# A change to a kernel

A Trainium2 kernel in raw Bass. Each change is traced through the code before it is run; then its result is given, and at the end why.

## The inputs

From the reference program:

~~~python
D_MODEL = 1024
BATCH = 1
SEQ = 128
DEPTH = 1
DEC_BATCH = 1
DEC_SEQ = 1024
PAST_LEN = 128
GRID_W = 64
CHUNK = 128
EPS = 1e-6
SSD_HEADS = 8
SSD_HEADDIM = 64
SSD_WIDTH = SSD_HEADS * SSD_HEADDIM
SSD_GROUPS = 2
SSD_STATE = 128
SSD_CONV = 5
XBC_DIM = SSD_WIDTH + 2 * SSD_GROUPS * SSD_STATE
RET_HEADS = 8
RET_KDIM = 64
RET_VDIM = 64
RET_QK_WIDTH = RET_HEADS * RET_KDIM
RET_V_WIDTH = RET_HEADS * RET_VDIM
ROPE_BASE = 10000.0
MIX_WIDTH = SSD_WIDTH + RET_V_WIDTH
PROJ_WIDTH = SSD_WIDTH + XBC_DIM + 2 * SSD_HEADS + 2 * RET_QK_WIDTH + 2 * RET_V_WIDTH
PEER_HEADS = 8
PEER_NKEYS = 128
PEER_EXPERTS = PEER_NKEYS * PEER_NKEYS
PEER_QDIM = 256
PEER_HALF = PEER_QDIM // 2
PEER_TOPK = 16
PEER_BLOCK = 128
kernel_name = 'hybrid_ssd_retention_peer_diffusion_step'
~~~

The reference program's inputs, by name, type and shape:

~~~text
x_prompt: float32 [1, 128, 1024]
x_sample: float32 [1, 1024, 1024]
state_ssd_fwd: float32 [1, 1, 8, 64, 128]
state_ssd_bwd: float32 [1, 1, 8, 64, 128]
state_ret_fwd: float32 [1, 1, 8, 64, 64]
state_ret_bwd: float32 [1, 1, 8, 64, 64]
c: float32 [1, 1024]
c_ctx: float32 [1024]
w_mod: float32 [1, 1024, 6144]
b_mod: float32 [1, 6144]
ln1_w: float32 [1, 1024]
w_in: float32 [1, 1024, 3600]
conv_w: float32 [1, 5, 1024]
conv_b: float32 [1, 1024]
dt_bias_f: float32 [1, 8]
dt_bias_b: float32 [1, 8]
a_log_f: float32 [1, 8]
a_log_b: float32 [1, 8]
d_skip: float32 [1, 8]
ssm_norm_w: float32 [1, 512]
ret_logit_f: float32 [1, 8]
ret_logit_b: float32 [1, 8]
ret_gn_w: float32 [1, 512]
ret_gn_b: float32 [1, 512]
w_out: float32 [1, 1024, 1024]
ln2_w: float32 [1, 1024]
peer_wq: float32 [1, 1024, 2048]
peer_keys: float32 [1, 8, 2, 128, 128]
peer_u: float32 [1, 16384, 1024]
peer_v: float32 [1, 16384, 1024]
lnf_w: float32 [1024]
~~~

## The kernel

This version passes the check below. Parts that the changes do not touch are left out, as marked.

~~~python
from contextlib import ExitStack
import numpy as np
import concourse.bass as bass
from concourse import mybir
F32 = mybir.dt.float32
F32R = mybir.dt.float32r
U32 = mybir.dt.uint32
ALU = mybir.AluOpType
ACT = mybir.ActivationFunctionType
AXX = mybir.AxisListType.X
UPTO = 99
P = 128
D = 1024
KD = D // P
NT = 9
T = NT * P
GT = 3
DENSE = NT - GT
TE = DENSE * P
HEADS = 8
HD = 64
W_ = HEADS * HD
# ... lines 23 to 29 left out
NKEY = 128
TOPK = 16
NSEL = HEADS * TOPK
NEG = -1e30
LOW = -3.0e38
class Chain:
    def __init__(self, eng, sem):
        self.eng, self.sem, self.base, self.n, self.per = eng, sem, 0, 0, None
# ... lines 38 to 44 left out
        self.base, self.n = n * self.per, 0
    def link(self, ins):
        ins.then_inc(self.sem, 1)
        self.n += 1
        self.eng.wait_ge(self.sem, self.base + self.n)
# ... lines 50 to 54 left out
def clear_sems(nc, sems):
    nums = sorted(s.num for s in sems)
    with nc.Block() as block:
        @block.gpsimd
        def _(pool):
            first = nums[0]
            for a, b in zip(nums, nums[1:] + [None]):
                if b != a + 1:
                    pool.sem_clear(range(first, a + 1))
                    first = b
def bcast_rows(row, n=P):
    return bass.AP(tensor=row.tensor, offset=row.offset, ap=[[0, n]] + list(row.ap)[-1:])
def modulation(nc, g):
    GW = 512
    NG = 2 * D // GW
    BLK = GW // P
    TG = 384
    with ExitStack() as ctx:
        sb = lambda n, s, d=F32: ctx.enter_context(nc.sbuf_tensor(n, s, d))
        sems = []
        sem = lambda n: new_sem(nc, ctx, n, sems)
# ... lines 76 to 89 stand in the diff
        def _(sp):
            def weights(n):
                sp.dma_start(wm[n][:], wv[:, :, n * GW:(n + 1) * GW]).then_inc(w_loaded[n], 16)
# ... lines 93 to 107 left out
        def _(act):
            act.wait_ge(first_in, 16)
            act.activation(cs[:], cT[:], ACT.Silu).then_inc(silu_done, 1)
            for k in range(KD):
# ... lines 112 to 148 stand in the diff
            own.link(dve.memset(one[:], 1.0 / D))
            for k in range(1, KD):
                dve.wait_ge(squared, k + 1)
                own.link(dve.tensor_tensor(sq[:, 0], sq[:, 0], sq[:, k], ALU.add))
            dve.sem_inc(summed, 1)
            dve.wait_ge(means_done, 1)
            own.link(dve.tensor_scalar(rs[:], means, EPS, None, ALU.add))
            dve.sem_inc(ms_ready, 1)
            dve.wait_ge(root_done, 1)
            dve.reciprocal(rs[:], rs[:]).then_inc(rs_ready, 1)
# ... lines 159 to 167 left out
            dve.wait_ge(cols_done, 1)
            dve.wait_ge(small, 48)
            own.link(dve.tensor_tensor(mod[:].rearrange("p v k s -> p (v k s)"), cols, bcol[:].rearrange("p v k s -> p (v k s)"), ALU.add))
            dve.tensor_copy(g.shift[:, 0], mod[:, 0])
            own.link(dve.scalar_tensor_tensor(g.gain[:, 0], mod[:, 1], 1.0, lnc[:], ALU.add, ALU.mult))
def twin(nc, ctx, name, shape):
    off = nc.sbuf_base
# ... lines 175 to 180 stand in the diff
    LAT = P + 2 * PAD
    TG = 384
    NB = XBC // P
    NQ = 3
    NG = TC // TW
    with ExitStack() as ctx:
        sb = lambda n, s, d=F32: ctx.enter_context(nc.sbuf_tensor(n, s, d))
        sems = []
        sem = lambda n: new_sem(nc, ctx, f"pi_{n}", sems)
# ... lines 190 to 192 left out
        acc = [sb(f"acc{i}", [P, WID - 2 * PAD]) for i in range(2)]
# ... lines 194 to 203 left out
        tile_done, tile_copied, group_done = sem("tile"), sem("tilecopied"), sem("group")
        st_stored = [sem(f"st{i}") for i in range(NQ)]
        wv, tv = (w.rearrange("(k p) n -> p k n", p=P) for w in (g.w_xbc, g.w_tok))
        wm, cb2 = [sb(f"wmr{i}", [P, D]) for i in range(2)], sb("cboth", [P, 2, D])
# ... lines 208 to 277 left out
        def _(pe):
            with pe.Fori(0, NB // 2) as i:
                for s in range(2):
                    pe.wait_ge(wx_lo_ready, i * 2 + s + 1)
                    pe.wait_ge(banks_free, i * 2 + s + 1)
                    for q in range(T // TG):
                        cols = slice(q * TG, (q + 1) * TG)
# ... lines 285 to 291 left out
            def group(grp, s):
                pe.wait_ge(wt_lo_ready, grp + 1)
                for t in range(NT):
                    rows = slice(t * P, (t + 1) * P)
                    if not (isinstance(grp, int) and grp * NT + t < NQ):
                        pe.wait_ge(tile_copied, grp * NT + (t - NQ + 1))
                    for k in range(KD):
                        for m, (h, w) in enumerate(((h_hi, wt_hi), (h_hi, wt_lo), (g.hT_lo, wt_hi))):
                            mm = pe.matmul(g.ps[t % NQ][:, 0:TW], h[:, k, rows], w[s][:, k, :],
                                           start=(k == 0 and m == 0), stop=(k == KD - 1 and m == 2))
                    mm.then_inc(tile_done, 1)
                pe.wait_ge(tile_done, grp * NT + NT)
                pe.sem_inc(group_done, 1)
# ... lines 305 to 311 left out
        def _(act):
# ... lines 313 to 324 left out
            def high(q):
                cols = slice(q * TG, (q + 1) * TG)
# ... lines 327 to 368 left out
            def group(grp, tiles):
                for t in tiles:
                    act.wait_ge(tile_done, grp * NT + t + 1)
                    act.wait_ge(st_stored[t % NQ], grp * (16 * NT // NQ) + (t // NQ) * 16 + 16)
                    act.activation(st[t % NQ][:], g.ps[t % NQ][:, 0:TW], ACT.Copy).then_inc(tile_copied, 1)
# ... lines 374 to 382 left out
        def _(dve):
# ... lines 384 to 399 left out
            for q in range(T // TG):
                cols = slice(q * TG, (q + 1) * TG)
# ... lines 402 to 449 left out
def decay_terms(nc, g):
    with ExitStack() as ctx:
        sb = lambda n, s, d=F32: ctx.enter_context(nc.sbuf_tensor(n, s, d))
        sems = []
        sem = lambda n: new_sem(nc, ctx, f"dc_{n}", sems)
# ... lines 455 to 460 left out
        loaded, x_ready, u_ready, w_ready, l_ready, a_ready = (sem(n) for n in ("ld", "x", "u", "w", "l", "a"))
# ... lines 462 to 555 left out
    mm = pe.matmul(bank[:], g.eye[:], g.mask[:, q // 2], start=True, stop=False, skip_group_check=True)
    for h in range(4):
        mm = pe.matmul(bank[:, h * P:(h + 1) * P], g.cum[:, r, 4 * q + h:4 * q + h + 1].broadcast_to([P, P]), g.ident[:],
                       start=False, stop=(h == 3), skip_group_check=True)
    return mm
def heads_bcast(ap):
    return ap.unsqueeze(2).broadcast_to([ap.shape[0], HEADS, HD])
# ... lines 563 to 567 left out
def chunk_terms(nc, g):
    QK, V = slice(0, 2 * W_), 2 * W_
    with ExitStack() as ctx:
        sb = lambda n, s, d=F32: ctx.enter_context(nc.sbuf_tensor(n, s, d))
        sems = []
        sem = lambda n: new_sem(nc, ctx, f"ch_{n}", sems)
# ... lines 574 to 582 left out
        small, zeroed, loaded = g.ch_small, sem("zeroed"), g.ch_loaded
# ... lines 584 to 588 left out
        h8 = lambda ap: ap.rearrange("p (h d) -> p h d", h=HEADS)
        row8 = lambda tt, t, d: tt[:, t, 8 * d:8 * d + 8].unsqueeze(2).broadcast_to([P, HEADS, HD])
# ... lines 591 to 665 left out
        def _(dve):
# ... lines 667 to 670 left out
            def turn(n):
                t, s = ORDER[n], n % 2
                dve.wait_ge(loaded[n % 3], 32 * (n // 3 + 1))
                qk = tk[n % 3][:, QK]
                v4 = lambda ap, i: ap.rearrange("p (h f i c) -> p h f i c", f=2, i=2, c=16)[:, :, :, i, :]
                sin = rope[:, t, 64:96].rearrange("p (f c) -> p f c", f=2).unsqueeze(1).broadcast_to([P, 16, 2, 16])
                dve.tensor_tensor(rp[:].rearrange("p (h c) -> p h c", c=HD), qk.rearrange("p (h c) -> p h c", c=HD),
                                  rope[:, t, 0:64].unsqueeze(1).broadcast_to([P, 16, HD]), ALU.mult)
                dve.tensor_tensor(v4(rt[:], 0), v4(qk, 1), sin, ALU.mult)
                link(dve.tensor_tensor(v4(rt[:], 1), v4(qk, 0), sin, ALU.mult))
                if n >= 2:
                    dve.wait_ge(fw_done, n - 1)
                dve.tensor_tensor(v4(rot[s][:], 0), v4(rp[:], 0), v4(rt[:], 0), ALU.subtract)
                link(dve.tensor_tensor(v4(rot[s][:], 1), v4(rp[:], 1), v4(rt[:], 1), ALU.add))
                dve.sem_inc(rot_ready, 1)
# ... lines 686 to 723 left out
        def _(pe):
# ... lines 725 to 748 left out
            for n in range(NT):
# ... lines 750 to 763 left out
                def states(xw, vw, x_bank, r_bank):
                    for gr in range(2):
                        cols = slice(gr * 256, (gr + 1) * 256)
                        pe.matmul(g.ps[x_bank][:, cols], xB[s][:, W_ + gr * P:W_ + (gr + 1) * P], xw[:, cols], start=True, stop=True)
                    for h in range(HEADS):
                        cols = slice(h * HD, (h + 1) * HD)
# ... lines 770 to 779 left out
                for h in range(HEADS):
                    cols = slice(h * HD, (h + 1) * HD)
                    mm = pe.matmul(g.ps[2][:, cols], dec[:, h, :], xB[s][:, cols], start=True, stop=True)
                mm.then_inc(y_done, 1)
                for h in range(HEADS):
                    cols = slice(h * HD, (h + 1) * HD)
                    mm = pe.matmul(g.ps[3][:, cols], Mr[:, h, :], tk[n % 3][:, V + h * HD:V + (h + 1) * HD], start=True, stop=True)
                mm.then_inc(r_done, 1)
def mix_tokens(nc, g):
    with ExitStack() as ctx:
        sb = lambda n, s, d=F32: ctx.enter_context(nc.sbuf_tensor(n, s, d))
        pair = lambda n, s: [sb(f"{n}{i}", s) for i in range(2)]
        sems = []
        sem = lambda n: new_sem(nc, ctx, f"mx_{n}", sems)
# ... lines 794 to 799 stand in the diff
        ycat, yT = pair("ycat", [P, 2 * W_]), sb("yT", [P, KD, P])
# ... lines 801 to 808 stand in the diff
         out_done, mixed, states_out, chain, zeroed, mixchain) = (
            sem(n) for n in ("srcopied", "inter", "interread", "state", "gates", "scales", "ms", "root", "ycat", "yTd", "yTr",
                             "outd", "mixed", "so", "chain", "zeroed", "mixchain"))
        h8 = lambda ap: ap.rearrange("p (h d) -> p h d", h=HEADS)
        row8 = lambda tt, t, d: tt[:, t, 8 * d:8 * d + 8].unsqueeze(2).broadcast_to([P, HEADS, HD])
# ... lines 814 to 816 left out
        def _(sp):
            def load(n):
                s, rows = n % 2, slice(n * P, (n + 1) * P)
                for dst, src in ((rec[s][:], g.rec_d[rows, :]), (cfr[s][:], g.cfr_d[n]), (qT[s][:], g.q_d[n]),
                                 (c_in[s][:], g.xbc_d[6 * P:, :].rearrange("(c p) t -> p c t", p=P)[:, :, rows]),
                                 (zg[s][:, 0:W_], g.tok_d[rows, 0:W_]), (zg[s][:, W_:], g.tok_d[rows, 4 * W_:5 * W_])):
                    sp.dma_start(dst, src).then_inc(loaded[s], 16)
            def load_x(n):
                if n >= 2:
                    sp.wait_ge(x_stored[n % 2], 16 * (n // 2))
# ... lines 827 to 832 stand in the diff
            load(1)
            load_x(0)
            load_x(1)
            for n in range(NT):
                if n == 0:
# ... lines 838 to 846 stand in the diff
                if n == 1:
                    sp.wait_ge(mixed, 1)
# ... lines 849 to 854 stand in the diff
        def _(pool):
            for n in range(NT):
# ... lines 857 to 863 stand in the diff
                else:
                    pool.wait_ge(gn_in, 32)
# ... lines 866 to 868 left out
        def _(act):
            def gates(n):
                s = n % 2
                act.wait_ge(loaded[s], 96 * (n // 2 + 1))
                act.activation(zg[s][:], zg[s][:], ACT.Silu).then_inc(gates_ready, 1)
            def store(n):
                act.wait_ge(mixed, n + 1)
                act.dma_start(g.x1_d[n * P:(n + 1) * P, :], xt[n % 2][:]).then_inc(x_stored[n % 2], 16)
# ... lines 877 to 879 left out
            def normed(n, banks, many):
                act.wait_ge(turned, n + 1)
                for k in range(many):
# ... lines 883 to 888 stand in the diff
            gates(1)
            for n in range(NT):
                act.wait_ge(ms_ready, n + 1)
                cols = 10 if n >= 2 else 9
                act.activation(st[:, 0:cols], st[:, 0:cols], ACT.Sqrt).then_inc(root_done, 1)
# ... lines 894 to 913 left out
        def _(dve):
            own = Chain(dve, chain)
            link = own.link
            link(dve.memset(sf[0][:], 0.0))
            link(dve.memset(sr[0][:, :, 0, :], 0.0))
            dve.sem_inc(zeroed, 1)
            def states(n):
# ... lines 921 to 931 stand in the diff
            def chain_of(n):
                s = n % 2
                y, r = rec[s][:, 0:W_], rec[s][:, W_:2 * W_]
                dve.wait_ge(inter_done, n + 1)
                dve.tensor_tensor(h8(t1[:]), h8(g.ps[0][:]), row8(g.EC, n, 0), ALU.mult)
                link(dve.tensor_tensor(h8(t2[:]), h8(g.ps[1][:]), row8(g.EC, n, 1), ALU.mult))
# ... lines 938 to 960 left out
                cols = 10 if n >= 2 else 9
# ... lines 962 to 964 left out
                if n == 0:
                    dve.wait_ge(nw_in, 16)
# ... lines 967 to 974 left out
            def mix(n):
# ... lines 976 to 978 left out
                dve.wait_ge(g1_in, 16 * min(n + 1, 2))
# ... lines 980 to 1009 left out
        def _(pe):
            def inter(n):
                s, b = n % 2, 0 if n == 0 else n + 1
                pe.wait_ge(loaded[s], 96 * (n // 2 + 1))
                pe.wait_ge(sr_copied, n + 1)
# ... lines 1015 to 1032 stand in the diff
                for k in range(KD):
                    mm = pe.transpose(g.ps[banks + k // 4][:, (k % 4) * P:(k % 4 + 1) * P], gained[:, k, :], g.ident[:])
                mm.then_inc(turned, 1)
            inter(0)
            for n in range(NT):
# ... lines 1038 to 1048 left out
                else:
                    pe.wait_ge(wo_in, 16)
# ... lines 1051 to 1073 left out
def score_lists(nc, g):
    CH = ((0, GT * P), (GT * P, GT * P + TE // 2), (GT * P + TE // 2, T))
    f = lambda ap: ap.bitcast(F32)
    with ExitStack() as ctx:
        sb = lambda n, s, d=F32: ctx.enter_context(nc.sbuf_tensor(n, s, d))
        sems = []
        sem = lambda n: new_sem(nc, ctx, f"sl_{n}", sems)
# ... lines 1081 to 1106 left out
        def _(act):
# ... lines 1108 to 1117 left out
            for k in range(KD):
                few, many = halves(k)
# ... lines 1120 to 1141 left out
        def _(pool):
# ... lines 1143 to 1145 left out
            for e in range(2):
                pool.wait_ge(g.u_hi_ready, e + 1)
                pool.tensor_tensor(g.u_lo[e][:], g.uw[e][:], f(g.u_hi[e][:]), ALU.subtract).then_inc(g.u_lo_ready, 1)
        @block.vector
        def _(dve):
            own = Chain(dve, chain)
            for k in range(KD):
                few, many = halves(k)
                dve.wait_ge(h_hi_ready, k + 1)
                dve.tensor_tensor(hg_lo[:, k, :], few, f(hg_hi[:, k, :]), ALU.subtract)
                dve.tensor_tensor(g.h_lo[:, k, :], many, f(g.h_hi[:, k, :]), ALU.subtract).then_inc(h_lo_ready, 1)
# ... lines 1157 to 1162 left out
        def _(pe):
# ... lines 1164 to 1194 left out
            for q in range(GT):
                for i in range(2):
                    for k in range(4):
# ... lines 1198 to 1208 stand in the diff
CHUNKS = TE // CT
HALF = TE // 2
def slots_between(n, a, b, e):
    done = lambda x: n * min(max(x - a, 0), b - a) // (b - a)
    return range(done(e), done(e + 1))
def u_rows_by(e):
    return U1 + (GT * NSEL - U1) * min(max(e + 1 - H1, 0), H2 - H1) // (H2 - H1)
# ... lines 1216 to 1222 left out
def hidden_and_gates(nc, g):
# ... lines 1224 to 1226 left out
    with ExitStack() as ctx:
        sb = lambda n, s, d=F32: ctx.enter_context(nc.sbuf_tensor(n, s, d))
        sems = []
        sem = lambda n: new_sem(nc, ctx, f"hg_{n}", sems)
        psem = lambda n, k=2: [sem(f"{n}{i}") for i in range(k)]
        pair = lambda n, s, d=F32: [sb(f"{n}{i}", s, d) for i in range(2)]
        uw, u_hi, u_lo = g.uw, g.u_hi, g.u_lo
# ... lines 1234 to 1240 left out
        top = g.big[:, 9472:9600].rearrange("p (h k) -> p h k", h=HEADS)
        pos = g.big[:, 9600:9728].bitcast(U32)
        idx = g.big[:, 9728:9728 + 2 * T].rearrange("p (t s k) -> p t s k", s=2, k=NSEL)
        topv = g.big[:, 9728 + 2 * T:9728 + 3 * T].rearrange("p (t k) -> p t k", t=NT)
        den = g.big[:, 9728 + 3 * T:9728 + 3 * T + NT * HEADS]
        first = g.big[:, 13312:13312 + GT * NSEL].rearrange("p (q k) -> p q k", q=GT)
        out = [g.big[:, i * P * CT:(i + 1) * P * CT] for i in range(2)]
        one, two = ([g.hT[:, 2 * i + s, 0:G * P].rearrange("p (g c) -> p g c", c=P) for s in range(R)] for i in range(2))
# ... lines 1249 to 1254 stand in the diff
        chain = sem("chain")
        i16 = iota[:, 0:TOPK].unsqueeze(1).broadcast_to([P, NSEL, TOPK])
        spread = lambda s: placef[:, :, s, :].unsqueeze(2).broadcast_to([P, HEADS, TOPK, TOPK])
# ... lines 1258 to 1260 left out
        def _(sp):
            sp.dma_start(iota[:], g.iota_d).then_inc(small, 16)
            sp.sem_inc(so_stored[0], 16)
            sp.sem_inc(so_stored[1], 16)
# ... lines 1265 to 1283 stand in the diff
        def _(act):
            def split_u(e, s, j):
                act.wait_ge(u_loaded[s], j * 16 + 16)
                act.activation(u_hi[s][:], uw[s][:], ACT.Copy).then_inc(u_hi_ready, 1)
            def gelu_half(e, s, b):
                act.wait_ge(s_done, e * 2 + b + 1)
                act.wait_ge(so_stored[b], e * 16 + 16)
# ... lines 1291 to 1298 left out
            act.sem_inc(g_stored[0], 16)
            act.sem_inc(g_stored[1], 16)
# ... lines 1301 to 1309 left out
            for d in range(DENSE):
                act.wait_ge(turned, d + 1)
                act.activation(sel3[:, :, d * P:(d + 1) * P], g.ps[d % 4][:, 0:3 * P].rearrange("p (c t) -> p c t", c=3),
                               ACT.Copy).then_inc(sel_copied, 1)
            def evacuate(r):
                s, t = r // 4 % 2, r % 4 * G
                if r % 4 == 0:
                    act.wait_ge(g_stored[s], r // 8 * 16 + 16)
                for b in range(2):
                    act.wait_ge(prod, r * 2 + b + 1)
                    act.activation(out[s].rearrange("p (c t) -> p t c", t=CT)[:, t + b * (G // 2):t + (b + 1) * (G // 2), :],
                                   g.ps[2 * (r % 2) + b][:].rearrange("p (t c) -> p t c", c=P), ACT.Copy).then_inc(copied, 1)
                if r + R < TE // G:
                    put_gates(r + R, r % R)
            def store_gates(c):
                act.wait_ge(copied, 8 * (c + 1) + 2 * R)
                act.dma_start(g.gates_d[c].rearrange("p b t -> p (b t)"), out[c % 2]).then_inc(g_stored[c % 2], 16)
# ... lines 1327 to 1347 left out
            for s in range(2):
                act.wait_ge(g_stored[s], 16 * (CHUNKS // 2 + 1))
        @block.gpsimd
        def _(pool):
            def gather(n):
# ... lines 1353 to 1363 left out
                pool.indirect_dma_start(rows[slot], None, table, bass.IndirectOffsetOnAxis(ap=g.pick[q][:, i:i + 1], axis=0)).then_inc(row_loaded[slot], 16)
            def low(e):
                pool.wait_ge(u_hi_ready, e + 1)
# ... lines 1367 to 1380 stand in the diff
            own = Chain(dve, chain)
            link = own.link
            def dot(n):
                slot, many, _ = row_slot(n)
                dve.wait_ge(row_loaded[slot], 16 * many)
# ... lines 1386 to 1427 left out
            link(dve.tensor_tensor(every, every, den.unsqueeze(2).broadcast_to([P, NT * HEADS, TOPK]), ALU.mult))
            for q in range(GT):
                z = dve.tensor_copy(g.gate01[q], topv[:, q])
            link(z)
            dve.sem_inc(sel_ready, 1)
# ... lines 1433 to 1438 stand in the diff
                    dve.wait_ge(prod, 2 * (r - R) + 2)
# ... lines 1440 to 1449 stand in the diff
            for q in range(GT):
                link(dve.tensor_tensor(g.dots[:, q], g.dots[:, q], g.gate01[q], ALU.mult))
            for n in range(V1):
                q, i = n % GT, n // GT
                slot, many, _ = row_slot(GT * NSEL + n)
                dve.wait_ge(row_loaded[slot], 16 * many)
# ... lines 1456 to 1459 left out
                    z = dve.scalar_tensor_tensor(g.hrow[:, q], rows[slot], g.dots[:, q, i:i + 1], g.hrow[:, q], ALU.mult, ALU.add)
# ... lines 1461 to 1469 stand in the diff
                    for i, (u, h) in enumerate(((u_hi, g.h_hi), (u_hi, g.h_lo), (u_lo, g.h_hi))):
# ... lines 1471 to 1478 stand in the diff
                pe.wait_ge(pair_ready, r + 1)
                for b in range(2):
                    pe.wait_ge(copied, r * 2 + b + 1)
                    for c in range(G // 2):
                        mm = pe.matmul(g.ps[2 * (q % 2) + b][:, c * P:(c + 1) * P], one[q % R][:, b * (G // 2) + c], two[q % R][:, b * (G // 2) + c],
# ... lines 1484 to 1491 left out
            for d in range(DENSE):
                if d >= 4:
                    pe.wait_ge(sel_copied, d - 3)
                for c, x in enumerate((idx[:, GT + d, 0], idx[:, GT + d, 1], topv[:, GT + d])):
                    mm = pe.transpose(g.ps[d % 4][:, c * P:(c + 1) * P], x, g.ident[:])
                mm.then_inc(turned, 1)
            pe.wait_ge(sel_copied, DENSE)
            with pe.Fori(0, PAIRS // 2) as m:
                for k in range(4):
                    for b in range(2):
# ... lines 1502 to 1511 stand in the diff
FINISH = (0, 1, 2, 3, 6, 4, 7, 5, 8)
def outputs(nc, g):
    RING, BL, TP = 8, 4, 3
    NB, TR = NE // BL, DENSE - TP
    f = lambda ap: ap.bitcast(F32)
    with ExitStack() as ctx:
        sb = lambda n, s, d=F32: ctx.enter_context(nc.sbuf_tensor(n, s, d))
# ... lines 1519 to 1534 stand in the diff
        ms_ready, root_done, chain, fin, stored = (sem(n) for n in ("ms", "root", "chain", "fin", "st"))
        ctx.callback(clear_sems, nc, sems)
# ... lines 1537 to 1539 left out
        def _(sp):
            def gates(j, i):
                sp.dma_start(gt[i][:], g.gates_d[:, :, bass.ds(j * BL, BL), :].rearrange("j p b t -> p j (b t)")).then_inc(g_loaded[i], 16)
            def loads(j, i):
                for k in range(BL):
# ... lines 1545 to 1553 stand in the diff
                for i in range(2):
                    sp.wait_ge(a_ready, m * (2 * BL) + BL * (i - 1))
                    gates(m * 2 + i, i)
                    sp.wait_ge(bank_done, m * (4 * TR) + 2 * TR * (i - 1))
                    loads(m * 2 + i, i)
# ... lines 1559 to 1564 left out
        def _(act):
            act.dma_start(g2[:], bcast_rows(g.mod_d[1, 5 * D:6 * D])).then_inc(g2_in, 16)
            def ready(e, s, m):
                act.wait_ge(v_loaded[s], m * 16 + 16)
                act.activation(v_hi[s][:], vw[s][:], ACT.Copy).then_inc(v_hi_ready, 1)
                act.wait_ge(a_ready, e + 1)
                act.activation(a_hi[s][:], a[s][:], ACT.Copy).then_inc(a_hi_ready, 1)
            def root(i):
                act.wait_ge(ms_ready, i + 1)
                act.activation(ss[:, 3 * i:3 * i + 3], ss[:, 3 * i:3 * i + 3], ACT.Sqrt).then_inc(root_done, 1)
# ... lines 1575 to 1585 left out
        def _(pool):
            pool.wait_ge(a_ready, BL + 1)
            for n in range(VO):
# ... lines 1589 to 1591 left out
                pool.indirect_dma_start(rows[n % NU], None, g.v_rows, bass.IndirectOffsetOnAxis(ap=g.pick[m % GT][:, m // GT:m // GT + 1], axis=0)).then_inc(row_loaded[n % NU], 16)
            pool.wait_ge(added, VO)
            pool.dma_start(g2_first, bcast_rows(g.mod_d[0, 5 * D:6 * D])).then_inc(first_in, 16)
# ... lines 1595 to 1695 left out
        def _(pe):
# ... lines 1697 to 1702 left out
            def kept(j, i, k, first=False):
                pe.wait_ge(v_lo_ready, j * BL + (k + 1))
                pe.wait_ge(a_lo_ready, j * BL + (k + 1))
# ... lines 1706 to 1708 left out
            def taken(j, i, t):
                for q in range(2):
                    pe.wait_ge(bank_read, j * (2 * TR) + (2 * t + q + 1))
# ... lines 1712 to 1722 left out
            def last_kept(t):
                pe.wait_ge(v_lo_ready, NE)
                pe.wait_ge(a_lo_ready, NE)
# ... lines 1726 to 1739 left out
def program(nc, g, ctx):
    sb = lambda n, s, d=F32: ctx.enter_context(nc.sbuf_tensor(n, s, d))
    lasting = []
    sem = lambda n: new_sem(nc, ctx, n, lasting)
# ... lines 1744 to 1749 stand in the diff
    g.ident = sb("ident", [P, P])
    g.gain, g.shift = sb("gain", [P, 2, KD, 2]), sb("shift", [P, 2, KD, 2])
    g.hT, g.hT_lo = twin(nc, ctx, "hT", [P, KD, T])
    with ExitStack() as head:
        g.wx, g.wx_lo = zip(*(twin(nc, head, f"wx{i}", [P, KD, P]) for i in range(2)))
# ... lines 1755 to 1758 left out
        sb = lambda n, s, d=F32: mixer.enter_context(nc.sbuf_tensor(n, s, d))
        g.DT, g.EC, g.WD, g.CD, g.NC = (sb(n, [P, NR, 16]) for n in ("DT", "EC", "WD", "CD", "NC"))
        g.SB, g.SBr = sb("SB", [P, NT + 1, W_]), sb("SBr", [HD, NT + 1, W_])
# ... lines 1762 to 1772 left out
    with ExitStack() as peer:
# ... lines 1774 to 1776 left out
        g.pick = [g.hT[:, q, D:T].bitcast(U32) for q in range(GT)]
        g.gate01 = [g.hT[:, GT + q, D:T] for q in range(GT)]
        with ExitStack() as wide:
            sb = lambda n, s, d=F32: wide.enter_context(nc.sbuf_tensor(n, s, d))
            g.h_hi, g.h_lo = sb("h_hi", [P, KD, TE], F32R), sb("h_lo", [P, KD, TE], F32R)
# ... lines 1782 to 1787 stand in the diff
            score_lists(nc, g)
            hidden_and_gates(nc, g)
        outputs(nc, g)
def rope_tables():
    nf = HD // 4
# ... lines 1793 to 1796 left out
    for half, pos in enumerate((t // 64, t % 64)):
# ... lines 1798 to 1801 left out
def kernel(**inputs):
# ... lines 1803 to 1855 left out
    for name, shape in scratch.items():
# ... lines 1857 to 1860 left out
    for name, shape in outs.items():
# ... lines 1862 to 1866 left out
    turn = lambda a: f(a.reshape(-1, HEADS, HD).transpose(1, 2, 0)[None, None])
    return (f(y[None, :P]), f(y[None, P:]), turn(r["ssd_f_out"]), turn(r["ssd_b_out"]), turn(r["ret_f_out"]), turn(r["ret_b_out"]))
~~~

## The check

Each version is built for the chip and then run in the instruction-level simulator with its race detector on. The run must end, and the outputs must be finite and agree with the reference within bounds. A version can fail by a data race, a semaphore race, a deadlock, NaN or inf, wrong values, a read of memory that it has not written, or a refusal by the build. The simulator fills memory that was never written with NaN and refuses most reads of bytes that still belong to an earlier tile.

## Change 1, to the kernel above

~~~diff
--- before.py
+++ after.py
@@ -76,14 +76,16 @@
         cT, cs = sb("cT", [P, KD, 2]), sb("cs", [P, KD, 2])
         wm = [sb(f"wm{i}", [P, KD, GW]) for i in range(NG)]
         bcol, lnc, mod = sb("bmodc", [P, 2, KD, 2]), sb("lnc", [P, KD, 2]), sb("modc", [P, 2, KD, 2])
-        sq, one, rs = sb("modsq", [P, KD, T]), sb("onecol", [P, 1]), sb("rstd", [P, NT])
+        sq, one, rs, row = sb("modsq", [P, KD, T]), sb("onecol", [P, 1]), sb("rstd", [P, NT]), sb("modrow", [2, 2 * D])
         small, first_in = sem("mod_small"), sem("mod_first")
         w_loaded, x_loaded, wx_in = [sem(f"mod_w{i}") for i in range(NG)], [sem(f"mod_x{i}") for i in range(KD // 2)], sem("mod_wx")
         silu_done, squared, summed, means_done = sem("mod_silu"), sem("mod_sq"), sem("mod_sum"), sem("mod_means")
         ms_ready, root_done, rs_ready, spread = sem("mod_ms"), sem("mod_root"), sem("mod_rs"), sem("mod_spread")
+        group_done, row_copied = sem("mod_group"), sem("mod_row")
         cols_done, wx_hi_done, chain_sem = sem("mod_cols"), sem("mod_wxhi"), sem("mod_chain")
         wv = g.w_mod.rearrange("(k p) n -> p k n", p=P)
         means, cols = g.ps[0][:, 0:NT], g.ps[1][:, 0:4 * KD]
+        bank = lambda n: g.ps[5 + n % 3][0:2, :]
         ctx.callback(clear_sems, nc, sems)
         block = ctx.enter_context(nc.Block())
         @block.sync
@@ -112,37 +114,51 @@
                 if k % 2 == 0:
                     act.wait_ge(x_loaded[k // 2], 16)
                 act.activation(sq[:, k], g.hT[:, k], ACT.Square).then_inc(squared, 1)
+            def copy_row(n):
+                act.wait_ge(group_done, n + 1)
+                act.activation(row[:, n * GW:(n + 1) * GW], bank(n), ACT.Copy).then_inc(row_copied, 1)
+            copy_row(0)
+            copy_row(1)
             act.wait_ge(ms_ready, 1)
             act.activation(rs[:], rs[:], ACT.Sqrt).then_inc(root_done, 1)
+            copy_row(2)
+            copy_row(3)
             act.wait_ge(wx_in, 16)
             act.activation(g.wx_hi[0][:], g.wx[0][:], ACT.Copy).then_inc(wx_hi_done, 1)
         @block.tensor
         def _(pe):
-            def columns(n, blocks):
-                for b in blocks:
-                    c = (n * BLK + b) * 2
-                    for k in range(KD):
-                        mm = pe.matmul(cols[:, c:c + 2], wm[n][:, k, b * P:(b + 1) * P], cs[:, k, :], start=(k == 0), stop=(k == KD - 1))
+            def group(n, ks):
+                for k in ks:
+                    mm = pe.matmul(bank(n), cs[:, k, :], wm[n][:, k, :], start=(k == 0), stop=(k == KD - 1))
+                return mm
+            def turn(n):
+                pe.wait_ge(row_copied, n + 1)
+                for b in range(n * BLK, (n + 1) * BLK):
+                    mm = pe.matmul(cols[:, 2 * b:2 * b + 2], row[0:2, b * P:(b + 1) * P], g.ident[0:2, 0:2], start=True, stop=True)
                 return mm
             pe.wait_ge(silu_done, 1)
             for n in range(2):
                 pe.wait_ge(w_loaded[n], 16)
-                columns(n, range(BLK))
+                group(n, range(KD)).then_inc(group_done, 1)
             pe.wait_ge(summed, 1)
             for t in range(NT):
                 mm = pe.matmul(means[:, t:t + 1], sq[:, 0, t * P:(t + 1) * P], one[:], start=True, stop=True)
             mm.then_inc(means_done, 1)
             pe.wait_ge(w_loaded[2], 16)
-            columns(2, range(2))
+            group(2, range(4))
             pe.wait_ge(small, 48)
             pe.wait_ge(rs_ready, 1)
             for t in range(NT):
                 mm = pe.matmul(g.ps[2 + t // 3][:, (t % 3) * P:(t % 3 + 1) * P], rs[:, t:t + 1].broadcast_to([P, P]), g.ident[:], start=True, stop=True)
                 if t % 3 == 2:
                     mm.then_inc(spread, 1)
-            columns(2, range(2, BLK))
+            group(2, range(4, KD)).then_inc(group_done, 1)
+            turn(0)
+            turn(1)
             pe.wait_ge(w_loaded[3], 16)
-            columns(3, range(BLK)).then_inc(cols_done, 1)
+            group(3, range(KD)).then_inc(group_done, 1)
+            turn(2)
+            turn(3).then_inc(cols_done, 1)
         @block.vector
         def _(dve):
             own = Chain(dve, chain_sem)
@@ -175,6 +191,8 @@
     assert off % 32 == 0
     whole = ctx.enter_context(nc.sbuf_tensor(name, shape, F32))
     return whole, nc.alloc_sbuf_tensor_at(name + "_rest", shape, F32R, offset=off)
+def twin_at(nc, name, shape, at):
+    return nc.alloc_sbuf_tensor_at(name, shape, F32, offset=at), nc.alloc_sbuf_tensor_at(name + "_rest", shape, F32R, offset=at)
 def project_in(nc, g):
     PAD = TAPS // 2
     WID = T + 4 * PAD
@@ -794,6 +812,9 @@
         rec, cfr, qT, c_in = pair("mxrec", [P, 3 * W_]), pair("mxcfr", [HD, W_]), pair("mxqT", [HD, HEADS, P]), pair("mxC", [P, 2, P])
         zg, xt = pair("mxzg", [P, 2 * W_]), pair("mxx", [P, D])
         sf, sr = pair("sf", [P, W_]), pair("sr", [HD, HEADS, 2, HD])
+        sf_latent = sb("sflatent", [P, W_])
+        f_state = lambda n: sf_latent if n == 1 else sf[n % 2]
+        r_state = lambda n: sr_latent if n == 1 else sr[n % 2]
         t1, sq, scaled, scaledr = (sb(n, [P, W_]) for n in ("t1", "sq", "scaled", "scaledr"))
         t2, gate = scaledr, [z[:].rearrange("p (i c) -> p i c", i=2) for z in zg]
         gwg, gbg = sb("gwg", [P, W_]), sb("gbg", [P, W_])
@@ -801,8 +822,9 @@
         st, mean = sb("fwst", [P, 10]), sb("mean", [P, HEADS])
         nw, gw, gb = (sb(f"fw{n}", [P, W_]) for n in ("nw", "gw", "gb"))
         g1, wo, gained = sb("g1", [P, D]), sb("wo", [P, KD, D]), sb("gained", [P, KD, P])
+        sr_latent = gained[0:HD].rearrange("p k (f d) -> p k f d", f=2)
         xn = gained[:].rearrange("p k c -> p (k c)")
-        gn_in, nw_in, wo_in, g1_in = sem("gnin"), sem("nwin"), sem("woin"), sem("g1in")
+        gn_in, nw_in, wo_in, g1_in, latent_in = sem("gnin"), sem("nwin"), sem("woin"), sem("g1in"), sem("latent")
         rs_ready, xn_ready, turned, tile_ready, last_root, last_ms = sem("rs"), sem("xn"), sem("turned"), sem("tile"), sem("lroot"), sem("lms")
         loaded, x_loaded, x_stored = [sem("ld0"), sem("ld1")], [sem("xl0"), sem("xl1")], [sem("xs0"), sem("xs1")]
         (sr_copied, inter_done, inter_read, state_ready, gates_ready, scales_ready, ms_ready, root_done, ycat_ready, yT_done, yT_ready,
@@ -827,6 +849,8 @@
                     sp.wait_ge(xn_ready, n - 1)
                 sp.dma_start(xt[n % 2][:], g.x_all[n * P:(n + 1) * P, :]).then_inc(x_loaded[n % 2], 16)
             load(0)
+            sp.dma_start(sf_latent[:], g.ssd_fwd_T).then_inc(latent_in, 16)
+            sp.dma_start(sr_latent[:, :, 0, :], g.ret_fwd_T.rearrange("n (h d) -> n h d", h=HEADS)).then_inc(latent_in, 16)
             sp.dma_start(gw[:], bcast_rows(g.gn_w)).then_inc(gn_in, 16)
             sp.dma_start(gb[:], bcast_rows(g.gn_b)).then_inc(gn_in, 16)
             sp.dma_start(nw[:], bcast_rows(g.ssm_w)).then_inc(nw_in, 16)
@@ -838,9 +862,6 @@
                     sp.wait_ge(state_ready, 1)
                     sp.dma_start(g.ssd_f_out, sf[1][:]).then_inc(states_out, 16)
                     sp.dma_start(g.ret_f_out.rearrange("n (h d) -> n h d", h=HEADS), sr[1][:, :, 0, :]).then_inc(states_out, 16)
-                    sp.wait_ge(states_out, 32)
-                    sp.dma_start(sf[1][:], g.ssd_fwd_T).then_inc(states_out, 16)
-                    sp.dma_start(sr[1][:, :, 0, :], g.ret_fwd_T.rearrange("n (h d) -> n h d", h=HEADS)).then_inc(states_out, 16)
                 if n + 2 < NT:
                     sp.wait_ge(ycat_ready, n + 1)
                     load(n + 2)
@@ -849,6 +870,7 @@
                     sp.dma_start(g1[:], bcast_rows(g.mod_d[1, 2 * D:3 * D])).then_inc(g1_in, 16)
                 if 2 <= n + 1 < NT:
                     load_x(n + 1)
+            sp.wait_ge(states_out, 32)
             for s in range(2):
                 sp.wait_ge(x_stored[s], 16 * (NT // 2 + 1 - s))
         @block.gpsimd
@@ -857,7 +879,7 @@
                 s, b = n % 2, 0 if n == 0 else n + 1
                 if n >= 2:
                     pool.wait_ge(inter_done, n - 1)
-                pool.tensor_copy(sr[s][:, :, 1, :], h8(g.SBr[:, b, :])).then_inc(sr_copied, 1)
+                pool.tensor_copy(r_state(n)[:, :, 1, :], h8(g.SBr[:, b, :])).then_inc(sr_copied, 1)
                 pool.wait_ge(gates_ready, n + 1)
                 if n:
                     pool.wait_ge(ycat_ready, n)
@@ -883,6 +905,7 @@
                     z = act.activation(g.hT[:, k, n * P:(n + 1) * P], g.ps[banks + k // 4][:, (k % 4) * P:(k % 4 + 1) * P],
                                        ACT.Identity, bias=g.shift[:, 1, k, min(n, 1):min(n, 1) + 1], scale=g.gain[:, 1, k, min(n, 1):min(n, 1) + 1])
                 z.then_inc(tile_ready, 1)
+            act.wait_ge(loaded[0], 96)
             act.dma_start(wo[:], g.w_out.rearrange("(k p) n -> p k n", p=P)).then_inc(wo_in, 16)
             act.dma_start(g1[:], bcast_rows(g.mod_d[0, 2 * D:3 * D])).then_inc(g1_in, 16)
             gates(0)
@@ -921,11 +944,13 @@
                 s, o = n % 2, 1 - n % 2
                 dve.wait_ge(loaded[s], 96 * (n // 2 + 1))
                 if n == 1:
-                    dve.wait_ge(states_out, 64)
+                    dve.wait_ge(latent_in, 32)
+                if n == 2:
+                    dve.wait_ge(states_out, 32)
                 if n:
                     dve.wait_ge(inter_done, n)
-                dve.tensor_tensor(h8(scaled[:]), h8(sf[s][:]), row8(g.CD, n, 0), ALU.mult)
-                link(dve.tensor_tensor(h8(scaledr[0:HD, :]), sr[s][:, :, 0, :], heads_bcast(g.CD[0:HD, NT, 0:8]), ALU.mult))
+                dve.tensor_tensor(h8(scaled[:]), h8(f_state(n)[:]), row8(g.CD, n, 0), ALU.mult)
+                link(dve.tensor_tensor(h8(scaledr[0:HD, :]), r_state(n)[:, :, 0, :], heads_bcast(g.CD[0:HD, NT, 0:8]), ALU.mult))
                 dve.tensor_tensor(sf[o][:], scaled[:], rec[s][:, 2 * W_:], ALU.add)
                 link(dve.tensor_tensor(sr[o][:, :, 0, :], h8(scaledr[0:HD, :]), h8(cfr[s][:]), ALU.add))
                 dve.sem_inc(state_ready, 1)
@@ -1015,18 +1040,18 @@
                 if n == 0:
                     pe.wait_ge(zeroed, 1)
                 elif n == 1:
-                    pe.wait_ge(states_out, 64)
+                    pe.wait_ge(latent_in, 32)
                 else:
                     pe.wait_ge(state_ready, n)
                 if n:
                     pe.wait_ge(inter_read, n)
                 for gr in range(2):
                     c, cols = c_in[s][:, gr, :], slice(gr * 256, (gr + 1) * 256)
-                    pe.matmul(g.ps[0][:, cols], c, sf[s][:, cols], start=True, stop=True)
+                    pe.matmul(g.ps[0][:, cols], c, f_state(n)[:, cols], start=True, stop=True)
                     pe.matmul(g.ps[1][:, cols], c, g.SB[:, b, cols], start=True, stop=True)
                 for h in range(HEADS):
                     mm = pe.matmul(g.ps[2 + h // 4][:, (h % 4) * P:(h % 4 + 1) * P], qT[s][:, h, :],
-                                   sr[s][:, h].rearrange("p f d -> p (f d)"), start=True, stop=True)
+                                   r_state(n)[:, h].rearrange("p f d -> p (f d)"), start=True, stop=True)
                 mm.then_inc(inter_done, 1)
             def turn(n, banks):
                 pe.wait_ge(xn_ready, n + 1)
@@ -1198,11 +1223,13 @@
                         mm = pe.transpose(g.ps[2 * q + i][:, k * P:(k + 1) * P], g.hT[:, 4 * i + k, q * P:(q + 1) * P], g.ident[:])
                     mm.then_inc(turned, 1)
 NE = NKEY
+BLOCK = 4
+PADW = NKEY * P + 7 * TE - (8 * D + 8 * TE + 2 * BLOCK * TE)
 H1 = 60
 H2 = H1 + 64
 NU = 8
 RING1, RING2 = 8, 12
-U1 = 128
+U1 = 104
 LEAD = 8
 V1 = 12
 CT = 32
@@ -1249,6 +1276,7 @@
         rows = [g.hT[:, i, 0:D] for i in range(RING1)] + [g.big[:, 8192 + i * D:8192 + (i + 1) * D] for i in range(8)]
         small, u_loaded, so_stored = sem("small"), g.u_loaded, psem("so")
         u_hi_ready, u_lo_ready, s_done, act_done = g.u_hi_ready, g.u_lo_ready, sem("s"), sem("act")
+        u_lo_mid = sem("ulomid")
         top_ready, exp_done, sel_ready, turned, sel_copied = sem("top"), sem("exp"), sem("sel"), sem("turned"), sem("selc")
         hot_ready, pair_ready, prod, copied, g_stored = sem("hot"), sem("pair"), sem("prod"), sem("copied"), psem("gst")
         picked, row_loaded, dots_done, gelu_done, added = sem("picked"), g.hg_rows, sem("dots"), sem("gelu"), sem("added")
@@ -1265,19 +1293,36 @@
             def store(e, b):
                 sp.wait_ge(act_done, e * 2 + b + 1)
                 sp.dma_start(g.s_d[bass.ds(e, 1), :, b * HALF:(b + 1) * HALF].rearrange("o p t -> p (o t)"), so[b][:]).then_inc(so_stored[b], 16)
-            def load(e, s):
-                sp.wait_ge(u_lo_ready, e - 1)
+            def load(e, s, freed, many):
+                sp.wait_ge(freed, many)
                 sp.dma_start(uw[s][:], g.u_T[bass.ds(e, 1)].rearrange("o p k c -> p (o k) c")).then_inc(u_loaded[s], 16)
-            load(2, 0)
-            load(3, 1)
-            with sp.Fori(0, NE // 2 - 2) as j:
-                for s in range(2):
-                    for b in range(2):
-                        store(j * 2 + s, b)
-                    load(j * 2 + (s + 4), s)
-            for e in range(NE - 4, NE):
+            load(2, 0, u_lo_ready, 1)
+            load(3, 1, u_lo_ready, 2)
+            for j0, j1, freed, base in ((0, H1 // 2 - 1, u_lo_ready, 3), (H1 // 2 - 1, H2 // 2 - 1, u_lo_mid, 3 - H1),
+                                        (H2 // 2 - 1, NE // 2 - 2, u_lo_ready, 3 + H1 - H2)):
+                with sp.Fori(j0, j1) as j:
+                    for s in range(2):
+                        for b in range(2):
+                            store(j * 2 + s, b)
+                        load(j * 2 + (s + 4), s, freed, j * 2 + (s + base))
+            def stores(e):
                 for b in range(2):
                     store(e, b)
+            stores(NE - 4)
+            for s in range(2):
+                sp.wait_ge(g_stored[s], 16 * (CHUNKS // 2 + 1))
+            sp.dma_start(g.gt[0][:], g.gates_d[:, :, 0:4, :].rearrange("j p b t -> p j (b t)")).then_inc(g.ou_g[0], 16)
+            stores(NE - 3)
+            for b in range(2):
+                sp.wait_ge(so_stored[b], 16 * (3 + 1))
+            for k in range(4):
+                sp.dma_start(g.vw[k][:], g.peer_v[:, k, :]).then_inc(g.ou_v[k], 16)
+            sp.dma_start(g.ga[0][:], g.s_d[0]).then_inc(g.ou_a[0], 16)
+            stores(NE - 2)
+            sp.wait_ge(u_lo_ready, NE - (H2 - H1))
+            for k in range(1, 3):
+                sp.dma_start(g.ga[k][:], g.s_d[k]).then_inc(g.ou_a[k], 16)
+            stores(NE - 1)
             for b in range(2):
                 sp.wait_ge(so_stored[b], 16 * (NE + 1))
         @block.scalar
@@ -1367,14 +1412,14 @@
                 pool.tensor_tensor(u_lo[e % 2][:], uw[e % 2][:], f(u_hi[e % 2][:]), ALU.subtract).then_inc(u_lo_ready, 1)
             for e in range(NE):
                 if e < H1:
-                    turn = slots_between(U1, 6, H1 - 4, e)
+                    turn = slots_between(U1, 6, H1 - 1, e)
                 else:
                     turn = range(min(u_rows_by(e - 1) + (LEAD if e > H1 else 0), GT * NSEL), min(u_rows_by(e) + LEAD, GT * NSEL))
                 for n in turn:
                     gather(n)
                 for n in slots_between(V1, H2 - 1, NE - 2, e):
                     gather(GT * NSEL + n)
-                if e + 2 < NE:
+                if e + 2 < H1 or H2 <= e + 2 < NE:
                     low(e + 2)
         @block.vector
         def _(dve):
@@ -1433,6 +1478,9 @@
             dve.wait_ge(sel_copied, DENSE)
             dve.wait_ge(dots_done, U1)
             numbers = iota[:].unsqueeze(1).broadcast_to([P, G, P])
+            def low(e):
+                dve.wait_ge(u_hi_ready, e + 1)
+                dve.tensor_tensor(u_lo[e % 2][:], uw[e % 2][:], f(u_hi[e % 2][:]), ALU.subtract).then_inc(u_lo_mid, 1)
             def group(r):
                 s = r % R
                 if r >= R:
@@ -1440,10 +1488,13 @@
                 for i, hot in enumerate((one[s], two[s])):
                     z = dve.tensor_tensor(hot, numbers, sel3[:, i, r * G:(r + 1) * G].unsqueeze(2).broadcast_to([P, G, P]), ALU.is_equal)
                     z.then_inc(hot_ready, 1)
+            low(H1)
             for p in range(PAIRS):
                 many = u_rows_by(H1 + 2 * p + 1) - u_rows_by(H1 + 2 * p - 1)
                 for i in range(THREE):
                     group(p * THREE + i)
+                    if i and (p or i == 2):
+                        low(H1 + 2 * p + i - 1)
                     n = dots(n, many * (i + 1) // THREE - many * i // THREE)
             assert n == GT * NSEL
             dve.wait_ge(gelu_done, 1)
@@ -1461,9 +1512,9 @@
                 z.then_inc(added, 1)
         @block.tensor
         def _(pe):
-            def half(e, s, b, first=False):
+            def half(e, s, b, first=False, split=u_lo_ready, base=0):
                 if b == 0:
-                    pe.wait_ge(u_lo_ready, e + 1)
+                    pe.wait_ge(split, e + (base + 1))
                 if not first:
                     pe.wait_ge(act_done, e * 2 + (b - 3))
                 for k in range(KD):
@@ -1471,8 +1522,8 @@
                         mm = pe.matmul(g.ps[4 + 2 * s + b][:, 0:HALF], u[s][:, k, :], h[:, k, b * HALF:(b + 1) * HALF],
                                        start=(k == 0 and i == 0), stop=(k == KD - 1 and i == 2))
                 mm.then_inc(s_done, 1)
-            def hidden(e, s, first=False):
-                half(e, s, 0, first)
+            def hidden(e, s, first=False, base=0):
+                half(e, s, 0, first, u_lo_ready, base)
                 half(e, s, 1, first)
             def product(r, q):
                 pe.wait_ge(hot_ready, r * 2 + 2)
@@ -1502,10 +1553,10 @@
                         i = k % 2 * 2 + b
                         if i < THREE:
                             product(m * (2 * THREE) + (k // 2 * THREE + i), k // 2 * THREE + i)
-                        half(m * 4 + (H1 + k), k % 2, b)
+                        half(m * 4 + (H1 + k), k % 2, b, False, u_lo_mid, -H1)
             with pe.Fori(H2 // 2, NE // 2) as j:
-                hidden(j * 2, 0)
-                hidden(j * 2 + 1, 1)
+                hidden(j * 2, 0, False, H1 - H2)
+                hidden(j * 2 + 1, 1, False, H1 - H2)
 VO = GT * NSEL - V1
 SHARE = (2, 3, 5, 2)
 STEPS = sum(SHARE) * 29
@@ -1519,16 +1570,17 @@
         sems = []
         sem = lambda n: new_sem(nc, ctx, f"ou_{n}", sems)
         psem = lambda n, k=RING: [sem(f"{n}{i}") for i in range(k)]
-        vw, v_lo = zip(*(twin(nc, ctx, f"vw{i}", [P, D]) for i in range(RING)))
-        a, a_lo = zip(*(twin(nc, ctx, f"ga{i}", [P, TE]) for i in range(RING)))
-        v_hi, a_hi = ([sb(f"{n}{i}", [P, w], F32R) for i in range(RING)] for n, w in (("v_hi", D), ("a_hi", TE)))
-        gt = [sb(f"gt{i}", [P, TE // CT, BL * CT]) for i in range(2)]
-        acc, g2, ss = sb("acc", [P, TR, D]), sb("g2", [P, D]), sb("fnss", [P, NT])
+        vw, v_lo, a, a_lo, gt = g.vw, g.v_lo, g.ga, g.ga_lo, g.gt
+        v_hi = [sb(f"v_hi{i}", [P, D], F32R) for i in range(RING)]
+        acc, g2 = sb("acc", [P, TR, D]), sb("g2", [P, D])
+        assert nc.sbuf_base == g.out_at
+        held = sb("held", [P, g.out_words])
+        a_hi, ss = [sb(f"a_hi{i}", [P, TE], F32R) for i in range(RING)], sb("fnss", [P, NT])
         rows = [g.hT[:, i, 0:D] for i in range(NU)]
         x = [g.hT[:, i, 0:D] for i in range(NT - 1)] + [g.hrow[:, 1]]
         g2_first, lnf = x[NT - 2], g.hrow[:, 0]
         yp = [gt[0][:].rearrange("p j t -> p (j t)")[:, i * D:(i + 1) * D] for i in range(TP)]
-        v_loaded, a_loaded, row_loaded, g_loaded = psem("vl"), psem("al"), g.ou_rows, psem("gl", 2)
+        v_loaded, a_loaded, row_loaded, g_loaded = g.ou_v, g.ou_a, g.ou_rows, g.ou_g
         v_hi_ready, v_lo_ready, a_ready, a_hi_ready, a_lo_ready = (sem(n) for n in ("vhi", "vlo", "a", "ahi", "alo"))
         bank_done, bank_read, tile_done = sem("bank"), sem("read"), sem("tile")
         added, g2_in, first_in, dense_in, late_in, first_done = (sem(n) for n in ("added", "g2", "xq", "xd", "late", "qdone"))
@@ -1545,9 +1597,7 @@
                     s, one = i * BL + k, bass.ds(j * BL + k, 1)
                     sp.dma_start(vw[s][:], g.peer_v[:, one, :].rearrange("p o d -> p (o d)")).then_inc(v_loaded[s], 16)
                     sp.dma_start(a[s][:], g.s_d[one, :, :].rearrange("o p t -> p (o t)")).then_inc(a_loaded[s], 16)
-            gates(0, 0)
-            loads(0, 0)
-            sp.wait_ge(v_loaded[1], 16)
+            sp.dma_start(a[3][:], g.s_d[3]).then_inc(a_loaded[3], 16)
             gates(1, 1)
             loads(1, 1)
             with sp.Fori(1, NB // 2) as m:
@@ -1744,6 +1794,7 @@
     g.pi_small, g.pi_wx, g.pi_wt = sem("pi_small"), [sem(f"pi_wx{i}") for i in range(2)], [sem(f"pi_wt{i}") for i in range(2)]
     g.hg_rows, g.ou_rows = [sem(f"hg_row{i}") for i in range(16)], [sem(f"ou_row{i}") for i in range(NU)]
     g.ch_small, g.ch_loaded = sem("ch_small"), [sem(f"ch_ld{i}") for i in range(3)]
+    g.ou_v, g.ou_a, g.ou_g = ([sem(f"ou_{n}{i}") for i in range(k)] for n, k in (("vl", 8), ("al", 8), ("gl", 2)))
     g.u_loaded, g.u_hi_ready, g.u_lo_ready = [sem(f"hg_ul{i}") for i in range(2)], sem("hg_uhi"), sem("hg_ulo")
     ctx.callback(clear_sems, nc, lasting)
     g.ps = [ctx.enter_context(nc.psum_tensor(f"ps{i}", [P, 512], F32)) for i in range(8)]
@@ -1782,6 +1833,17 @@
             g.big_at = nc.sbuf_base
             g.big = sb("big", [P, NKEY * P])
             g.uw, g.u_hi, g.u_lo = ([sb(f"{n}{i}", [P, KD, P], d) for i in range(2)] for n, d in (("uw", F32), ("u_hi", F32R), ("u_lo", F32R)))
+            big_end = g.big_at + 4 * NKEY * P
+            g.out_at, g.out_words = g.big_at, 8 * D + 8 * TE + 2 * BLOCK * TE + PADW
+            lay = [g.big_at + 4 * w for w in (0, BLOCK * TE, BLOCK * TE + 4 * D)]
+            later = lay[2] + 4 * TE
+            g.gt_at = [lay[0], later + 16 * D]
+            g.vw_at = [lay[1] + 4 * D * k for k in range(4)] + [later + 4 * D * k for k in range(4)]
+            g.a_at = [lay[2]] + [big_end + 4 * TE * k for k in range(7)]
+            assert later + 16 * D + 4 * BLOCK * TE <= big_end and g.out_at + 4 * g.out_words == big_end + 4 * TE * 7
+            g.gt = [nc.alloc_sbuf_tensor_at(f"gt{i}", [P, CHUNKS, BLOCK * CT], F32, offset=at) for i, at in enumerate(g.gt_at)]
+            g.vw, g.v_lo = zip(*(twin_at(nc, f"vw{i}", [P, D], at) for i, at in enumerate(g.vw_at)))
+            g.ga, g.ga_lo = zip(*(twin_at(nc, f"ga{i}", [P, TE], at) for i, at in enumerate(g.a_at)))
             g.best = g.big[:, 0:2304].rearrange("p (t h k) -> p t h k", t=NT, h=NL)
             g.place = g.big[:, 2304:4608].bitcast(U32).rearrange("p (t h k) -> p t (h k)", t=NT, h=NL)
             g.late = g.big[:, 15232:15232 + T]
~~~

### Trace

1. Hunks in order.
- Modulation: row `modrow [2,2048]`, `bank(n)` in ps5/6/7, semaphores `group_done` and `row_copied`, new PE and ACT order.
- `twin_at`: allocation at a given offset.
- mix_tokens: `sf_latent`, `sr_latent` inside `gained`, `latent_in`; `states_out` now ends at 32; ACT waits `loaded[0]` before `wo`.
- Constants: `BLOCK`, `PADW`, U1 128→104.
- hidden_and_gates: `u_lo_mid`, split SP load loops, early output-stage loads, pool skips lows 60..123, DVE takes them, PE waits rebased.
- outputs: tensors from `g`, `held`, first loads removed.
- program: `ou_v/ou_a/ou_g`, layout.

2. Modulation arithmetic. `matmul(bank(n), cs[:, k, :], wm[n][:, k, :])` has lhsT [128,2] and rhs [128,512], so the output is [2,512] fp32, exactly one bank. `turn` has lhsT row[0:2,128] and rhs ident[0:2,0:2], giving [128,2] at columns 2b, b = 0..15. That is the old c = (n*4+b)*2 layout. The identity is read after `small` >= 48, the same wait that guards the spread matmuls reading it.

3. Modulation order. Could group(3), in ps5, overwrite row 0 before it is copied? PE passes turn(0), which waits `row_copied` >= 1, first. Group 2 stays open in ps7 across spread matmuls in ps2..4; `first_mm` clears only its own bank, so its partial sum survives. ACT does copies 0 and 1 (group_done 1 and 2, both before PE waits `summed`), then the root, then copy 2 (group_done 3 comes after rs_ready, which needs that root), then copy 3 (needs turn(1), row_copied 2, already given). No cycle. ACT reads ps5, 6, 7 while PE is in another bank each time.

4. Latent states. `sr_latent` is [64,8,2,64] over gained[0:64]. SP writes half 0 and pool at n=1 writes half 1. PE inter(1) waits `latent_in` 32 and sr_copied 2; DVE states(1) waits 32. Both DMAs are needed for 32, so the shared semaphore is safe.

5. Is `gained` overwritten as `xn` too early? The body that writes it is left out. The printed `cols = 10 if n >= 2 else 9` puts the second norm's root of tile n-2 into chain_of(n), so xn(0) follows ACT's third root. chain_of(2) first waits inter_done 3; inter(2) waits state_ready 2, which comes after states(1), and PE is in order past inter(1). Every latent read is therefore behind that wait. Whether mix(0) uses `xn` as scratch is unseen.

6. The removed block. sf[1] and sr[1] half 0 are read by the output DMAs. Next writer: states(0) wrote them, states(1) writes sf[0], states(2) writes sf[1]. states(2) waits `states_out` 32 and inter_done 2. SP issues the stores on state_ready 1, so there is no cycle, and it waits 32 at the end. Pool at n=3 writes only half 1.

7. Mix space in bytes. Local: 43008 for rec/cfr/qT/C/zg/xt, sf+sr 12288, sf_latent 2048, four work rows 8192, gwg/gbg 4096, ycat 8192, yT 4096, st+mean 72, nw/gw/gb 6144, g1 4096, wo 32768, gained 4096: 129096. Outer: ident 512, gain+shift 256, hT 36864, five tables of at least 10 rows 3200, SB+SBr 40960: 81792. Sum 210888 against about 212,800. Lines 1762 to 1772 are unseen, so the total is not closed, but it fits on what is printed.

8. Low counts. `u_lo_ready`: e = 0,1 in score_lists, pool 2..59 and 124..127, 64 in all. `u_lo_mid`: low(60); p=0 skips i=1 and does 61 at i=2; p=1 does 62, 63; p=31 does 122, 123. That is 64, in order. PE mid waits e-59: e=60 gives 1, e=123 gives 64. PE tail waits e-63: e=124 gives 61, e=127 gives 64. All match.

9. SP loads. Loop A has j=0..28: e=61 waits u_lo_ready 60, low(59). Loop B has j=29..60: e=62 waits mid 1, low(60); e=125 waits 64, low(123). Loop C has j=61: e=126 waits 122+3-64 = 61, low(124); e=127 waits 62. uw is always free. Stores cover 0..123, then 124..127.

10. Does DVE low create a cycle? DVE runs group(3p), group(3p+1), low(60+2p), group(3p+2), low(61+2p). group(r) waits product r-2 (hT slots 2i+s give R=2). PE runs product 3p, half(e,0), product 3p+1, half(e,1), product 3p+2, half(e+1,0). low(60+2p) needs product 3p-1, which precedes half(59+2p,0): available. low(61+2p) needs product 3p, before half(60+2p,0): available. SP stuck at load(62) has already stored 58; gelu(59) and the sel copies need no more. ACT's put_gates(3p+2) follows evacuate(3p), by which time split_u(60+2p), two steps earlier, should be done; the loop order in lines 1327 to 1347 is unseen.

11. Does DVE writing u_lo[0] for 62 overtake PE reading 60? The old pool low also waited only `u_hi_ready`. u_hi[0] itself can only be rewritten after PE's reads of 60, so the wait on its completion carries u_lo too. Operands are SBUF on DVE, legal.

12. U1=104 is 13*8, and 384-104 = 280 leaves 4 mod 12, as 256 did. Gathers reach 104 at e=58, the DVE sum is 104+280 = 384, so the assertion holds. With no lows pacing it, pool runs ahead. The old e=60 turn already asked for 12 rows at once before any further low, so ring waits must lie in the unseen gather lines, not in pacing.

13. Early loads. Words: gt0 0..3072, vw0-3 to 7168, ga0 to 7936, later vw to 12032, gt1 to 15104. `out` is 0..8192 and gathered rows begin at 8192. The first loads follow both g_stored totals, so out is drained and gates_d complete. s_d[0..2] are read after so_stored 64, which covers stores 0..2. ga1 and ga2 take bytes 0..6144 past big, inside uw0/uw1 (8192). They wait u_lo_ready 64, pool's last read; DVE's mid reads precede it through PE and ACT. ga3, reaching u_hi, is loaded in the next stage.

14. Does SP's g_stored wait hang? It sits after stores(124); the last product, 95, precedes half(123,0). ACT's final gate store should be issued before gelu(126), which needs store(125); its place is unseen.

15. outputs. v_hi 32768 + acc 12288 + g2 4096 = 49152 equals h_hi+h_lo, so `nc.sbuf_base == g.out_at` holds. out_words is 21760 = 16384+5376. Total: 37632 + 49152 + 87040 + a_hi 24576 + ss 36, plus hrow 12288 and dots 1536 as used: 212260, under about 212,800 by about 550. Lines 1774 to 1776 are unseen. Semaphore counts: v 0..3, a 0..3 and g 0 each get one 16 before `ready`, as before; they are lasting and not cleared between stages.

16. Weighing. No printed line gives a fault. The remaining risks are the narrow space in outputs and mix, ACT's unseen order, and scratch use of `gained`. The riskiest new access is loading ga1/ga2 over uw, closed by `sp.wait_ge(u_lo_ready, NE - (H2 - H1))`. The version is expected to pass.

Verdict before the run: it passes the check (chance of passing: 80 in 100).

### Result

The version passed the check.

## Why change 1 passed

A near version read memory that it had not written, or went out of bounds:

~~~text
RuntimeError: Attempt to read data for sbuf tensor ga0_15133 (id: 187) accessed memory that's potentially conflicting with
  - first_a0_8513 (line 1277, 
~~~

From that version to this one:

~~~diff
--- before.py
+++ after.py
@@ -1273,7 +1273,4 @@
         first = g.big[:, 13312:13312 + GT * NSEL].rearrange("p (q k) -> p q k", q=GT)
         out = [g.big[:, i * P * CT:(i + 1) * P * CT] for i in range(2)]
-        first_gt = nc.alloc_sbuf_tensor_at("first_gt", [P, CHUNKS, 4 * CT], F32, offset=g.gt_at[0])[:]
-        first_vw = [nc.alloc_sbuf_tensor_at(f"first_vw{k}", [P, D], F32, offset=g.vw_at[k])[:] for k in range(4)]
-        first_a = [nc.alloc_sbuf_tensor_at(f"first_a{k}", [P, TE], F32, offset=g.a_at[k])[:] for k in range(3)]
         one, two = ([g.hT[:, 2 * i + s, 0:G * P].rearrange("p (g c) -> p g c", c=P) for s in range(R)] for i in range(2))
         rows = [g.hT[:, i, 0:D] for i in range(RING1)] + [g.big[:, 8192 + i * D:8192 + (i + 1) * D] for i in range(8)]
@@ -1315,15 +1312,15 @@
             for s in range(2):
                 sp.wait_ge(g_stored[s], 16 * (CHUNKS // 2 + 1))
-            sp.dma_start(first_gt, g.gates_d[:, :, 0:4, :].rearrange("j p b t -> p j (b t)")).then_inc(g.ou_g[0], 16)
+            sp.dma_start(g.gt[0][:], g.gates_d[:, :, 0:4, :].rearrange("j p b t -> p j (b t)")).then_inc(g.ou_g[0], 16)
             stores(NE - 3)
             for b in range(2):
                 sp.wait_ge(so_stored[b], 16 * (3 + 1))
             for k in range(4):
-                sp.dma_start(first_vw[k], g.peer_v[:, k, :]).then_inc(g.ou_v[k], 16)
-            sp.dma_start(first_a[0], g.s_d[0]).then_inc(g.ou_a[0], 16)
+                sp.dma_start(g.vw[k][:], g.peer_v[:, k, :]).then_inc(g.ou_v[k], 16)
+            sp.dma_start(g.ga[0][:], g.s_d[0]).then_inc(g.ou_a[0], 16)
             stores(NE - 2)
             sp.wait_ge(u_lo_ready, NE - (H2 - H1))
             for k in range(1, 3):
-                sp.dma_start(first_a[k], g.s_d[k]).then_inc(g.ou_a[k], 16)
+                sp.dma_start(g.ga[k][:], g.s_d[k]).then_inc(g.ou_a[k], 16)
             stores(NE - 1)
             for b in range(2):
@@ -1574,11 +1571,9 @@
         sem = lambda n: new_sem(nc, ctx, f"ou_{n}", sems)
         psem = lambda n, k=RING: [sem(f"{n}{i}") for i in range(k)]
-        vw, v_lo = zip(*(twin_at(nc, f"vw{i}", [P, D], at) for i, at in enumerate(g.vw_at)))
-        a, a_lo = zip(*(twin_at(nc, f"ga{i}", [P, TE], at) for i, at in enumerate(g.a_at)))
+        vw, v_lo, a, a_lo, gt = g.vw, g.v_lo, g.ga, g.ga_lo, g.gt
         v_hi = [sb(f"v_hi{i}", [P, D], F32R) for i in range(RING)]
         acc, g2 = sb("acc", [P, TR, D]), sb("g2", [P, D])
         assert nc.sbuf_base == g.out_at
         held = sb("held", [P, g.out_words])
-        gt = [nc.alloc_sbuf_tensor_at(f"gt{i}", [P, TE // CT, BL * CT], F32, offset=at) for i, at in enumerate(g.gt_at)]
         a_hi, ss = [sb(f"a_hi{i}", [P, TE], F32R) for i in range(RING)], sb("fnss", [P, NT])
         rows = [g.hT[:, i, 0:D] for i in range(NU)]
@@ -1847,4 +1842,7 @@
             g.a_at = [lay[2]] + [big_end + 4 * TE * k for k in range(7)]
             assert later + 16 * D + 4 * BLOCK * TE <= big_end and g.out_at + 4 * g.out_words == big_end + 4 * TE * 7
+            g.gt = [nc.alloc_sbuf_tensor_at(f"gt{i}", [P, CHUNKS, BLOCK * CT], F32, offset=at) for i, at in enumerate(g.gt_at)]
+            g.vw, g.v_lo = zip(*(twin_at(nc, f"vw{i}", [P, D], at) for i, at in enumerate(g.vw_at)))
+            g.ga, g.ga_lo = zip(*(twin_at(nc, f"ga{i}", [P, TE], at) for i, at in enumerate(g.a_at)))
             g.best = g.big[:, 0:2304].rearrange("p (t h k) -> p t h k", t=NT, h=NL)
             g.place = g.big[:, 2304:4608].bitcast(U32).rearrange("p (t h k) -> p t (h k)", t=NT, h=NL)
~~~

The place most likely to break was the early load: bytes filled at the end of `hidden_and_gates` and read in `outputs`. The version passes there because writer and reader use one tensor. `g.ga`, `g.vw` and `g.gt` are allocated once in `program`. The loads write `g.ga[0][:]`, `g.vw[k][:]` and `g.gt[0][:]`, and `outputs` takes the same objects through `vw, v_lo, a, a_lo, gt = g.vw, g.v_lo, g.ga, g.ga_lo, g.gt`.

The near version loaded the same offsets through `first_gt`, `first_vw` and `first_a`, then allocated new `vw`, `ga` and `gt` tensors over them in `outputs`. Its message names the pair: a read of `ga0` met bytes belonging to `first_a0`. The address, `g.a_at[0]`, and the awaited semaphore were the same in both versions, so neither a wrong offset nor a missing wait explains the refusal. The rule, from the message and the stated check, is that the simulator ties written bytes to the tensor that wrote them.

The bytes are also free when loaded. The `g_stored` waits drain `out` before gt0, vw0 to vw3 and ga0 go over it. `sp.wait_ge(u_lo_ready, NE - (H2 - H1))` asks for 64, the last Pool split, before ga1 and ga2 go over `uw`.

The trace in hindsight. Step 13 came closest to deciding: its word layout and its waits recount correctly (gt0 to 3072, vw3 to 7168, ga0 to 7936, `out` to 8192; u_lo_ready 64). It treated the early loads only as bytes and order, and never asked under which tensor they are written and then read, which is what the near version got wrong.

Steps 5, 7, 10, 11, 12, 14 and 15 rested partly on left-out lines. Step 11 took ACT's order before rewriting `u_hi` as given; step 12 inferred ring waits. The pass settles the space totals and, for the simulator, the cycle doubts and scratch use of `gained`; it settles nothing else about the chip.

To carry over. When a load is moved into an earlier stage over reused SBUF bytes, check besides the waits that the later stage reads through the very tensor that the load wrote, not a second one allocated at the same offset.
